# A change to a kernel

A Trainium2 kernel in raw Bass. Each change is traced through the code before it is run; then its result is given, and at the end why.

## The inputs

From the reference program:

~~~python
D_MODEL = 1024
BATCH = 1
SEQ = 256
DEPTH = 2
GRID_W = 64
CTX_LEN = 256
N_MIXERS = 2
N_ATTN_LAYERS = (DEPTH + N_MIXERS - 1) // N_MIXERS
N_LRU_LAYERS = DEPTH // N_MIXERS
HEAD_DIM = 64
N_HEADS = D_MODEL // HEAD_DIM
N_KV_HEADS = 4
GQA_GROUP = N_HEADS // N_KV_HEADS
WINDOW = 128
BLOCK = 128
ROPE_BASE = 10000.0
D_RNN = 1280
LRU_BLOCK_W = 256
N_LRU_BLOCKS = D_RNN // LRU_BLOCK_W
CONV_W = 4
CONV_LEFT = 2
LRU_C = 8.0
D_FF = 4 * D_MODEL
N_MOD = 6
EPS = 1e-6
NEG_INF = -1e30
DEPTH_2 = 1
N_Q_HEADS = 8
N_KV_HEADS_2 = 2
GQA_GROUP_2 = N_Q_HEADS // N_KV_HEADS_2
ATTN_W = N_Q_HEADS * HEAD_DIM
KV_W = N_KV_HEADS_2 * HEAD_DIM
Q_BLOCK = 128
ROPE_THETA = 10000.0
SSD_HEAD_DIM = 64
SSD_HEADS = 8
SSD_W = SSD_HEADS * SSD_HEAD_DIM
SSD_GROUPS = 2
HEADS_PER_GROUP = SSD_HEADS // SSD_GROUPS
D_STATE = 64
D_CONV = 7
CONV_CH = SSD_W + 2 * SSD_GROUPS * D_STATE
CHUNK = 128
SPLIT_SIZES = (ATTN_W, KV_W, KV_W, SSD_W, CONV_CH, 2 * SSD_HEADS, 2 * D_MODEL)
N_EXPERT_GROUPS = 4
def setup_inputs(seed=0):
    out = dict(first_inputs(seed))
    for name, value in second_inputs(seed + 1).items():
        if name != "x":
            out[name + "_2"] = value
    return out
def setup_inputs(seed=0):
    import zlib
    import numpy as np
    out = dict(_drawn_inputs(seed))
    spreads = {}
    factors = {'attn_sink': 8.0,
     'lru_conv_b': 2.769,
     'lru_b_a': 47.172,
     'lru_b_i': 23.423,
     'b_gate_2': 2.882,
     'q_norm_w_2': 8.0,
     'k_norm_w_2': 7.913,
     'conv_b_2': 3.245,
     'ssd_norm_w_2': 3.311,
     'b_router_group_2': 8.0,
     'b_router_expert_2': 20.876,
     'norm_ffn_w_2': 3.922}
    for name, (base, spread) in spreads.items():
        noise = np.random.default_rng([zlib.crc32(name.encode()), seed]).standard_normal(out[name].shape)
        drawn = base * np.exp(spread * noise) if base else spread * noise
        out[name] = __import__('jax').numpy.asarray(drawn.astype(out[name].dtype))
    for name, factor in factors.items():
        out[name] = (out[name] * factor).astype(out[name].dtype)
    return out
~~~

## The kernel

This version passes the check below. Parts that the changes do not touch are left out, as marked.

~~~python
import math
from contextlib import ExitStack
import numpy as np
import concourse.bass as bass
from concourse import mybir
from concourse.alu_op_type import AluOpType as ALU
ACT = mybir.ActivationFunctionType
F32 = mybir.dt.float32
F32R = mybir.dt.float32r
BF16 = mybir.dt.bfloat16
I32 = mybir.dt.int32
AX = mybir.AxisListType
ds = bass.ds
P = 128
D = 1024
KT = D // P
TX = 256
FF = 4096
HD = 64
# ... lines 20 to 30 left out
    def __init__(self, base, per=0, trips=1):
        self.base, self.per, self.trips = base, per, trips
    def at(self, lane):
        if self.per == 0:
            return self.base
        if lane.i is None:
            return self.base + self.per * (self.trips - 1)
        assert self.base > 0, "a wait on a register must stay positive"
        return lane.i * self.per + self.base
class Plan:
    def __init__(self, sem, psum):
        self.sem, self.psum = sem, psum
        self.uses = [0] * 8
        self.full = [0] * 8
# ... lines 45 to 50 left out
class Lane:
    def __init__(self, eng, name, plan):
        self.eng, self.name, self.plan, self.sem = eng, name, plan, plan.sem
        self.count = {}
        self.last = None
        self.i = None
        self.per, self.uper, self.unit_per, self.trips = {}, {}, 0, 1
        self.unit = 0
        self.ada = 0
    def at(self, name, value):
        v = value.at(self) if isinstance(value, Affine) else value
        assert not isinstance(v, int) or v > 0, (self.name, name, v)
        return self.sem(name), v
    def mark(self, name=None):
        name = name or self.name + "_step"
        c = self.count[name] = self.count.get(name, 0) + 1
        self.last = (name, Affine(c, self.per.get(name, 0), self.trips))
        return self.sem(name), 1
# ... lines 69 to 73 left out
        k, per = self.plan.uses[b], self.uper.get(b, 0) if self.i is not None else 0
# ... lines 75 to 77 left out
    def fill(self, key):
        pair = self.mark(f"bank{self.plan.entry[key]['b']}_full")
# ... lines 80 to 84 left out
        self.last = self.plan.freed(key)
# ... lines 86 to 88 left out
    def loop(self, trips, per, units=0, banks=None):
# ... lines 90 to 92 left out
        self.lane, self.trips, self.per, self.units, self.banks = lane, trips, per, units, banks
# ... lines 94 to 99 left out
        ln.per, ln.uper, ln.unit_per, ln.trips = self.per, self.banks, self.units, self.trips
# ... lines 101 to 123 left out
        ln.i, ln.per, ln.uper, ln.unit_per, ln.trips = None, {}, {}, 0, 1
        step = ln.name + "_step"
        ln.last = (step, Affine(ln.count.get(step, 0))) if ln.count.get(step) else None
def build(nc, x, c, ctx_in, c_ctx, ada_w, ada_b, norm_g, mlp_w1, mlp_w2, attn_w_qkv, attn_w_o, attn_sink,
# ... lines 128 to 132 left out
    with ExitStack() as stack:
# ... lines 134 to 138 left out
        def sem(name):
            if name not in sems:
                sems[name] = stack.enter_context(nc.semaphore(name))
            return sems[name]
# ... lines 143 to 148 left out
        hhi = sb("act_hi", [P, KT, 512], F32R)
        hlo = sb("act_lo", [P, KT, 512], F32R)
        fhi = sb("ff_hi", [P, 4, 512], F32R)
        flo = sb("ff_lo", [P, 4, 512], F32R)
        RING_PAIRS = [(t, q) for q in (2, 3, 0, 1) for t in ("weights_hi", "weights_lo")]
# ... lines 154 to 159 left out
        WORK = sb("work", [P, 11264])
        tbuf = sb("turn", [P, 2, 512])
# ... lines 162 to 170 left out
        colA = sb("col_scale", [P, KT, 2])
        colB = sb("col_shift", [P, KT, 2])
# ... lines 173 to 300 left out
        def split_hi(act, n=1):
            for _ in range(n):
                u, per = act.unit, unit_step(act)
                if act.i is None and u >= CAP.get("act", TOTAL[0] - 12 * NEXP):
                    return
                if u >= NRING:
                    act.eng.wait_ge(*act.at(USED, Affine(u - NRING + 1, per)))
                act.eng.wait_ge(*act.at(*landed(act, u)))
                act.eng.activation(whi[u % NRING][:], landing(act, u)[:], ACT.Copy).then_inc(sem("hi_ready"), 1)
                act.unit += 1
        def split_lo(dve, n=1):
            for _ in range(n):
                u, per = dve.unit, unit_step(dve)
                if dve.i is None and u >= CAP.get("dve", TOTAL[0] - 12 * NEXP):
                    return
                if u >= NRING:
                    dve.eng.wait_ge(*dve.at(USED, Affine(u - NRING + 1, per)))
                dve.eng.wait_ge(*dve.at("hi_ready", Affine(u + 1, per)))
                dve.eng.tensor_tensor(wlo[u % NRING][:], landing(dve, u)[:],
                                      whi[u % NRING][:].bitcast(F32), ALU.subtract).then_inc(sem("lo_ready"), 1)
                dve.unit += 1
# ... lines 322 to 331 left out
        def unit_end(pe, ins, key=None):
            ins.then_inc(sem(USED), 1)
            pe.last = (USED, Affine(pe.unit, unit_step(pe), pe.trips))
            if key is not None:
                plan.entry[key]["full"] = pe.last
# ... lines 337 to 341 left out
            return m
        NORMS = ["n0", "n0b", "n1", "n1b", "n2", "n3"]
# ... lines 344 to 359 stand in the diff
        def part_src(tag, part, d):
            w = P * len(PARTS[tag][part])
            per = KT // len(TURN_BANKS[tag][part])
            return psum[TURN_BANKS[tag][part][d // per]][:, (d % per) * w:(d % per) * w + w]
        def squared_at(tag, tt, n):
            return sem("tile_y_square"), (0 if tag == "n0b" else 8) + 2 * tt + n + 1
        def turn_pe(pe, tag, part, xn_of):
            tiles = PARTS[tag][part]
            per = KT // len(TURN_BANKS[tag][part])
            for d in range(KT):
                bank = TURN_BANKS[tag][part][d // per]
                if d % per == 0 and plan.uses[bank]:
                    pe.eng.wait_ge(*pe.bank_free(bank))
                ps = part_src(tag, part, d)
                for j, tt in enumerate(tiles):
                    if d == 0:
                        pe.eng.wait_ge(*tile_at(tag, "xn", tt))
                    m = pe.eng.transpose(ps[:, j * P:(j + 1) * P], xn_of(tt)[:, d * P:(d + 1) * P], ident[:])
                m.then_inc(*pe.mark("turned_pe"))
        def turn_act(act, tag, part, shift):
            cols, who = part_cols(tag, part), part if len(PARTS[tag][part]) == 2 else 0
            per = KT // len(TURN_BANKS[tag][part])
            for d in range(KT):
                if d % per == 0:
                    act.eng.wait_ge(*turned_at(tag, "pe", part, d + per - 1))
                ps = part_src(tag, part, d)
                if not shift:
# ... lines 387 to 402 stand in the diff
                                              ALU.subtract)
                else:
                    i = dve.eng.scalar_tensor_tensor(out=hlo[:, d, cols], in0=part_src(tag, part, d),
                                                     scalar=colA[:, d, 0:1], in1=hhi[:, d, cols].bitcast(F32),
                                                     op0=ALU.mult, op1=ALU.subtract)
                i.then_inc(*dve.mark("turned_lo"))
        def y_stats_act(act, tt, halves, name):
# ... lines 410 to 414 left out
            bias = cc[:, 28:29]
            if len(halves) == 2:
                bias = cc[:, 29:30]
                act.eng.activation(bias, cc[:, 2 * tt:2 * tt + 1], ACT.Identity, scale=1.0 / D,
                                   bias=cc[:, 28:29]).then_inc(*act.mark())
                act.eng.wait_ge(*act.own())
            last = 2 * tt + len(halves) - 1
            act.eng.activation(cc[:, 8 + tt:9 + tt], cc[:, last:last + 1], ACT.Sqrt, scale=1.0 / D,
                               bias=bias).then_inc(*act.mark("tile_" + name))
        def x_stats_act(act, tt, ready, junk):
# ... lines 425 to 427 left out
            act.eng.activation(cc[:, 20 + tt:21 + tt], cc[:, 16 + tt:17 + tt], ACT.Sqrt, scale=1.0 / D,
                               bias=cc[:, 28:29]).then_inc(*act.mark("tile_x_root"))
        def x_new_dve(dve, tag, tt, T):
            dve.eng.wait_ge(*tile_at(tag, "y_root", tt))
            dve.eng.reciprocal(cc[:, 12 + tt:13 + tt], cc[:, 8 + tt:9 + tt]).then_inc(*dve.mark())
            dve.eng.wait_ge(*dve.own())
            dve.eng.scalar_tensor_tensor(out=XC[:, tt, :], in0=T, scalar=cc[:, 12 + tt:13 + tt], in1=XC[:, tt, :],
                                         op0=ALU.mult, op1=ALU.add).then_inc(*dve.mark("tile_x"))
            dve.eng.wait_ge(*dve.own())
        def xn_dve(dve, tag, tt, xn):
            dve.eng.wait_ge(*tile_at(tag, "x_root", tt))
            dve.eng.reciprocal(cc[:, 24 + tt:25 + tt], cc[:, 20 + tt:21 + tt]).then_inc(*dve.mark())
            dve.eng.wait_ge(*dve.own())
            dve.eng.tensor_scalar(xn, XC[:, tt, :], cc[:, 24 + tt:25 + tt], None, ALU.mult).then_inc(*dve.mark("tile_xn"))
# ... lines 442 to 471 left out
        def ring_before(p):
            pair = RING_PAIRS[ada_buf(p) - 6][1]
            return max(u for u in range(12) if u % NRING // 2 == pair) + 1
        def ada_load(g, first, end):
            for p in range(first, end):
                pair, k = p // 8, p % 8
# ... lines 478 to 482 left out
                g.dma_start(ada_in[ada_buf(p)][:], ada_w[pair // 3, k * P:(k + 1) * P,
                                                         (pair % 3) * 2048:(pair % 3) * 2048 + 2048]).then_inc(
# ... lines 485 to 510 left out
        def first_cols_pe(pe, half, bank):
# ... lines 512 to 516 left out
            m.then_inc(*pe.fill(("ada0", half, "cols")))
            plan.entry[("ada", 0, "cols")] = plan.entry[("ada0", half, "cols")]
        def first_ada_act(act, half):
            act.eng.wait_ge(*act.filled(("ada0", half)))
            if half:
                act.eng.wait_ge(*act.filled(("ada0", 0, "cols")))
            act.eng.activation(ada_m[:, 0:256], plan.bank(("ada0", half))[:, 0:256],
                               ACT.Copy).then_inc(*act.free(("ada0", half)))
        def first_ada_dve(dve, half):
            dve.eng.wait_ge(*dve.filled(("ada0", half, "cols")))
# ... lines 527 to 529 left out
            for w in range(2):
                for m in range(2):
                    dst = MC[:, 0, m, d0:d0 + 4, w].rearrange("p (q j) -> p q j", q=2)
                    bias = params[:, 0, m * 8 + d0:m * 8 + d0 + 4].rearrange("p (q j) -> p q j", q=2)
# ... lines 534 to 544 left out
        def ada_pe(pe, bank, n=1):
            for _ in range(n):
# ... lines 547 to 549 left out
                pair, k = p // 8, p % 8
# ... lines 551 to 575 left out
        def ada_dve(dve, pair):
# ... lines 577 to 580 left out
            bias = params[:, 0, layer * 48 + m0 * 8:layer * 48 + m0 * 8 + 16].rearrange("p (q j) -> p q j", q=4)
# ... lines 582 to 608 left out
        def mlp_pe(pe, tag, ntt):
            T = ntt * P
# ... lines 611 to 639 left out
        def mlp_act(act, tag, ntt, nsplit):
            T = ntt * P
            for m in range(4):
# ... lines 643 to 646 left out
                act.eng.activation(tbuf[:, m % 2, 0:T], ps[:, 0:T], ACT.Relu).then_inc(*act.free((tag, "h", m)))
                act.eng.wait_ge(*act.own())
                act.eng.activation(fhi[:, m, 0:T], tbuf[:, m % 2, 0:T], ACT.Square).then_inc(*act.mark(tag + "_m"))
                split_hi(act, nsplit)
            split_hi(act, 4)
        def mlp_dve(dve, tag, ntt, Y, nsplit):
            T = ntt * P
            for m in range(4):
# ... lines 655 to 658 left out
                dve.eng.tensor_tensor(flo[:, m, 0:T], tbuf[:, m % 2, 0:T],
                                      fhi[:, m, 0:T].bitcast(F32), ALU.subtract).then_inc(*dve.mark(tag + "_f"))
# ... lines 661 to 671 left out
        def ff_at(group, what, n):
            names = list(FF)
            return sem(f"ff_{what}"), sum(FF[g] for g in names[:names.index(group)]) + n
# ... lines 675 to 693 left out
        def hidden_act(act, group, idx, tag, part, m, cols):
            act.eng.wait_ge(*act.filled((tag, part, m)))
            if idx >= 2:
                act.eng.wait_ge(*ff_at(group, "lo", idx - 1))
            act.eng.activation(tbuf[:, m % 2, cols], psum[m][:, cols], ACT.Relu).then_inc(*act.free((tag, part, m)))
            act.eng.wait_ge(*act.own())
            act.eng.activation(fhi[:, m, cols], tbuf[:, m % 2, cols], ACT.Square).then_inc(*act.mark("ff_hi"))
        def hidden_dve(dve, group, idx, m, cols):
# ... lines 702 to 705 left out
            dve.eng.tensor_tensor(flo[:, m, cols], tbuf[:, m % 2, cols], fhi[:, m, cols].bitcast(F32),
                                  ALU.subtract).then_inc(*dve.mark("ff_lo"))
        def mlp_first_y_pe(pe, tag, group, ntt):
            for n in range(2):
                for fp in range(2):
                    wh, wl = unit_begin(pe, (2, 512))
                    for tt in range(ntt):
# ... lines 713 to 717 left out
                        for f in range(2):
                            half = 2 * tt // ntt
                            if n == 0 and 2 * tt % ntt == 0 and FF[group] >= 4 * half + 4:
                                pe.eng.wait_ge(*ff_at(group, "lo", 4 * half + 2 * fp + f + 1))
# ... lines 722 to 727 left out
        def mlp_first_y_dve(dve, tag, ntt, Y, splits):
            for n in range(2):
                for tt in range(ntt):
                    key = (tag, "y", n, tt)
                    dve.eng.wait_ge(*dve.filled(key))
                    dve.eng.tensor_copy(Y[:, tt, n * 512:n * 512 + 512], plan.bank(key)[:]).then_inc(*dve.free(key))
                    split_lo(dve, splits[n] if tt == ntt - 1 else 0)
            dve.eng.wait_ge(*dve.own())
        def mlp_last_y_pe(pe, tag, group, tt, views, u0, f0, last):
            for n in range(2):
# ... lines 738 to 741 left out
                for fp in range(2):
# ... lines 743 to 745 left out
                    for f in range(2):
                        if n == 0:
                            pe.eng.wait_ge(*ff_at(group, "lo", f0 + 2 * fp + f + 1))
                        tok = slice(tt * P, (tt + 1) * P)
                        mm = three(pe, psum[bank][:], wh[:, f, :], wl[:, f, :], fhi[:, 2 * fp + f, tok],
                                   flo[:, 2 * fp + f, tok], fp == 0 and f == 0, fp == 1 and f == 1, False)
                    if last:
# ... lines 753 to 760 stand in the diff
                i.then_inc(*dve.free((tag, "yl", n, tt)))
                dve.eng.wait_ge(*dve.own())
        def y_gated_dve(dve, T, Y, row):
            dve.eng.tensor_tensor(T, Y, row, ALU.mult).then_inc(*dve.mark())
# ... lines 765 to 776 left out
        FOUR, TWO = [0, 1, 2, 3], [0, 1]
# ... lines 778 to 784 left out
        Y4, Y2 = work(0, 4, D), work(0, 2, D)
        rows_a, rows_b, rows_1 = work(0, 2, D), work(8192, 2, D), work(4096, 2, D)
        gated_a, xn_a = work(2048, 2, D), work(6144, 2, D)
        gated_b = work(6144, 2, D)
# ... lines 789 to 801 left out
        R, I, SUM, GT = work(0, 4, 512), work(2048, 4, 512), work(5120, 10, TX), work(7680, 10, TX)
# ... lines 803 to 957 left out
        def _(t):
# ... lines 959 to 1102 left out
            u0, views = pe.unit, []
            for tt in FOUR:
                for n in range(2):
# ... lines 1106 to 1111 left out
                    for kq in range(4):
# ... lines 1113 to 1116 left out
                        for kk in range(2):
                            k = 2 * kq + kk
                            m = three(pe, psum[bank][:], wh[:, kk, :], wl[:, kk, :], hhi[:, k, tok], hlo[:, k, tok],
                                      k == 0, k == KT - 1, False)
                        if tt == 3:
                            release(pe, m, u0 + 4 * n + kq, ("wo", n, tt) if kq == 3 else None)
                        elif kq == 3:
                            m.then_inc(*pe.fill(("wo", n, tt)))
                if tt == 2:
                    turn_pe(pe, "n0b", 0, lambda tt: xn_a[:, tt % 2, :])
# ... lines 1127 to 1136 stand in the diff
                                  part == 1, u0 + m)
            XTOK, CTOK = slice(0, TX), slice(TX, 512)
            first_hidden("m0f", "n0b", (XTOK, CTOK), lambda: turn_pe(pe, "n0b", 1, lambda tt: xn_a[:, tt % 2, :]))
            mlp_first_y_pe(pe, "m0f", "m0_first", 4)
            mlp_loop(pe, "m0", 4, 6, 8, lambda i: mlp_pe(pe, "m0", 4))
            u0, hviews, yviews = pe.unit, [], []
            def last_hidden(part, m):
                if part == 0:
                    hviews.append(unit_begin(pe, (KT, P)))
                hidden_pe(pe, "m0l", part, m, hviews, CTOK if part else XTOK, None, part == 1, u0 + m)
# ... lines 1147 to 1149 left out
            for tt in (0, 1):
                mlp_last_y_pe(pe, "m0l", "m0_last", tt, yviews, u0 + 4, 0, False)
            for m in (1, 2, 3):
                last_hidden(1, m)
# ... lines 1154 to 1164 stand in the diff
                            t.wait_ge(*turned_at("n1", "lo", 0, max(k, 1)))
                        mm = three(pe, ps[:, m * TX:m * TX + TX], wh[:, k, :], wl[:, k, :], hhi[:, k, 0:TX],
                                   hlo[:, k, 0:TX], k == 0 and m == 0, k == KT - 1, True)
                    unit_end(pe, mm, ("gelu", n) if m else None)
            def lru_rec(n):
                for m in (0, 1):
# ... lines 1171 to 1174 left out
                    for k in range(KT):
                        if n == 0 and m == 0:
                            t.wait_ge(*turned_at("n1", "lo", 1, k))
# ... lines 1178 to 1180 left out
            def lru_gates(n):
                t.wait_ge(sem("u_split"), 2 * n + 2)
                for kind, b0 in (("a", 4), ("i", 0)):
                    wh, wl = unit_begin(pe, (2, 2, 256))
                    for md in range(4):
# ... lines 1186 to 1191 left out
                            mm = three(pe, ps[:], wh[:, d, k, m * P:m * P + P], wl[:, d, k, m * P:m * P + P], uh, ul,
                                       k == 0, k == 1, True)
                        if md < 3:
# ... lines 1195 to 1202 stand in the diff
                    lru_rec(n + 1)
                    if n:
                        lru_gelu(n + 1)
                lru_gates(n)
            def lru_out_mm(n, tt, kp, wh, wl):
                for kk in range(2):
# ... lines 1209 to 1211 left out
                    yh, yl = rnn_tile(hhi, k), rnn_tile(hlo, k)
# ... lines 1213 to 1228 left out
            u0, views = pe.unit, []
            for tt in TWO:
                for n in range(2):
                    if tt == 0:
                        views.append(unit_begin(pe, (2, 512)))
                    mm = lru_out_mm(n, tt, RB - 1, *views[n])
                    if tt:
                        release(pe, mm, u0 + n, ("lo", n, tt))
# ... lines 1237 to 1248 stand in the diff
            for m in range(4):
                hviews.append(unit_begin(pe, (KT, P)))
                hidden_pe(pe, "m1l", 0, m, hviews, XTOK, None, True, u0 + m)
            for tt in TWO:
                mlp_last_y_pe(pe, "m1l", "m1_last", tt, yviews, u0 + 4, 0, tt == 1)
            turn_pe(pe, "n2", 0, lambda tt: Y2[:, tt, :])
            def tok_major(key, units, shape, banks, srch, srcl, kts, cols=512, ready=None):
                k = 0
                for u in range(units):
                    wh, wl = unit_begin(pe, shape)
                    for tt in TWO:
# ... lines 1260 to 1263 left out
                        for kk in range(shape[0]):
# ... lines 1265 to 1267 left out
                            last = k + kk == kts - 1
# ... lines 1269 to 1275 left out
            def by_tile(key, units, banks, srch, srcl, ready, between=None):
                u0, views = pe.unit, []
# ... lines 1278 to 1662 left out
        def _(s):
# ... lines 1664 to 1673 left out
            norm_act(act, "n0", PAIRS, xn0, lambda g: (sem(("x_in", "ctx_in")[g]), 16))
# ... lines 1675 to 1680 left out
            for d in range(KT):
# ... lines 1682 to 1688 left out
                for w in range(2):
                    i = s.activation(tbuf[:, d % 2, w * 256:w * 256 + 256], ps[:, w * 256:w * 256 + 256], ACT.Identity,
                                     scale=colA[:, d, w:w + 1], bias=colB[:, d, w:w + 1])
# ... lines 1692 to 1724 left out
            for h in range(33):
                if h < 32:
# ... lines 1727 to 1731 left out
                    for i in range(2):
                        s.wait_ge(*act.filled(("S", h, i)))
                        ps = plan.bank(("S", h, i))
                        s.activation(prob[h % 3][:, i, 0:nk], ps[:, 0:nk], ACT.Exp, bias=sm[:, 0, at + i:at + i + 1],
                                     scale=HD ** -0.5,
# ... lines 1737 to 1754 left out
                if h == 31:
                    s.wait_ge(sem("lam_abs"), 1)
                    s.activation(scr[:, 1, 0:20], scr[:, 0, 0:20], ACT.Exp, scale=-1.0).then_inc(*act.mark("lam_exp"))
# ... lines 1758 to 1767 left out
            def x_stats(tag, tt, junk):
                x_stats_act(act, tt, tile_at(tag, "x", tt), junk)
            def sum_stats(tag, tt, Y):
                y_stats_act(act, tt, [(act.freed((tag, "yl", 1, tt)), Y[:, tt, :], spare.rearrange("p a b -> p (a b)"))],
                            "y_root")
            for tt in (0, 1):
                wo_stats(tt)
# ... lines 1775 to 1783 stand in the diff
            split_hi(act, 2)
            for m in (1, 2, 3):
                hidden_act(act, "m0_first", m, "m0f", 0, m, slice(0, TX))
            split_hi(act, 2)
            turn_act(act, "n0b", 1, True)
# ... lines 1789 to 1800 left out
            sum_stats("m0l", 0, Y4)
            split_hi(act, 1)
            x_stats("n1", 0, Y4[:, 0, :])
            sum_stats("m0l", 1, Y4)
            last_hidden(5, 1, 1)
            x_stats("n1", 1, Y4[:, 1, :])
            for m in (2, 3):
                last_hidden(4 + m, 1, m)
# ... lines 1809 to 1819 stand in the diff
                             ACT.Gelu_apprx_tanh).then_inc(*act.free(("gelu", n)))
            turn_act(act, "n1", 1, True)
            lru_gelu(0)
            lru_gelu(1)
            def lru_a(n):
                for m in (0, 1):
# ... lines 1826 to 1830 left out
                    s.activation(U[n % 2][:, m, :], ps[:], ACT.Identity, scale=params[:, 2, 20 + c:21 + c],
                                 bias=params[:, 2, 40 + c:41 + c]).then_inc(*act.mark("tap0"))
# ... lines 1833 to 1835 left out
            def lru_b(n):
                for m, kind, dst, col in ((0, "a", R, 50), (0, "i", I, 70), (1, "a", R, 50), (1, "i", I, 70)):
                    if n and kind == "a":
                        s.wait_ge(sem("lru_sum"), 2 * n - 1 + m)
                    for md in (2 * m, 2 * m + 1):
# ... lines 1841 to 1843 left out
                        s.activation(dst[:, md, :], ps[:], ACT.Sigmoid,
                                     bias=params[:, 2, col + c:col + c + 1]).then_inc(*act.free((kind, n, md)))
                s.wait_ge(*act.own())
                s.wait_ge(sem("coef"), 1)
                for md in range(4):
                    c = (md % 2) * 10 + 2 * n + md // 2
                    s.activation(A[:, md, :], R[:, md, :], ACT.Exp, scale=coef[:, c:c + 1]).then_inc(*act.mark("lru_decay"))
                s.wait_ge(*act.own())
                for md in range(4):
                    c = (md % 2) * 10 + 2 * n + md // 2
                    s.activation(R[:, md, :], R[:, md, :], ACT.Tanh, scale=ncoef[:, c:c + 1]).then_inc(*act.mark())
# ... lines 1855 to 1865 left out
            spread_act(act, "g1b", rows_1[:, 1:2, :], 1)
            split_hi(act, 2)
# ... lines 1868 to 1877 stand in the diff
                split_hi(act, 2 if m == 3 else 1)
            split_hi(act, 2)
            mlp_loop(act, "m1", 2, 6, 8, lambda i: mlp_act(act, "m1", 2, 1))
# ... lines 1881 to 1894 stand in the diff
            def gates_out(n):
                for tt in TWO:
# ... lines 1897 to 1919 left out
            def xbc_tap(m):
                s.wait_ge(*act.filled(("xbc", m)))
                ps = plan.bank(("xbc", m))
                s.activation(xbt(m), ps[:, 0:TX], ACT.Identity, scale=params[:, 3, 18 + m:19 + m],
                             bias=params[:, 1, 100 + m:101 + m]).then_inc(*act.mark("tap0_2"))
# ... lines 1925 to 1940 left out
            for b in range(5):
# ... lines 1942 to 1949 left out
                for hh in range(4):
                    s.wait_ge(*act.filled(("S2", b, hh // 2)))
                    ps = plan.bank(("S2", b, hh // 2))
                    i = s.activation(prob2[:, hh, :], ps[:, (hh % 2) * 256:(hh % 2) * 256 + 256], ACT.Exp,
                                     bias=sm[:, 0, hh:hh + 1], scale=HD ** -0.5, accum_out=sm[:, 1, hh:hh + 1])
# ... lines 1955 to 1959 left out
                if b == 0:
                    s.wait_ge(sem("dt_abs"), 1)
                    s.activation(scr[:, 1, 0:32], scr[:, 0, 0:32], ACT.Exp, scale=-1.0).then_inc(*act.mark())
# ... lines 1963 to 1985 left out
            for it in range(2):
# ... lines 1987 to 1990 left out
                s.activation(rstd[:, it:it + 1], ss[:, it:it + 1], ACT.Sqrt, scale=1.0 / 512,
                             bias=cc[:, 28:29]).then_inc(*act.mark("ssd_sd"))
            for d in range(4):
# ... lines 1994 to 1997 left out
                s.activation(tbuf[:, d % 2, 0:TX], ps[:, 0:TX], ACT.Copy,
                             scale=params[:, 1, 96 + d:97 + d]).then_inc(*act.free(("turns", d)))
            split_hi(act, 6)
            for d in range(KT):
# ... lines 2002 to 2006 left out
                s.activation(tbuf[:, d % 2, 0:TX], ps[:, 0:TX], ACT.Copy).then_inc(*act.free(("turnm", d)))
# ... lines 2008 to 2010 left out
            s.wait_ge(*norm_at("n3", "col", 1))
# ... lines 2012 to 2076 left out
        def _(v):
            dve = Lane(v, "dve", plan)
            def cols(layer, first, gain_row, name):
# ... lines 2080 to 2114 left out
            for d in range(KT):
# ... lines 2116 to 2120 left out
                v.tensor_tensor(hlo[:, d, :], tbuf[:, d % 2, :], hhi[:, d, :].bitcast(F32),
                                ALU.subtract).then_inc(*dve.mark("norm_h"))
# ... lines 2123 to 2182 left out
            for h in range(34):
# ... lines 2184 to 2212 left out
                if h >= 3 and h % 2:
# ... lines 2214 to 2219 left out
                    v.tensor_copy(hhi[:, chunks, tok], ov).then_inc(*dve.mark())
                    v.wait_ge(*dve.own())
                    v.tensor_tensor(hlo[:, chunks, tok], ov, hhi[:, chunks, tok].bitcast(F32),
                                    ALU.subtract).then_inc(*dve.free(("O", b)))
# ... lines 2224 to 2232 left out
            def wo_gated(tt):
                for n in range(2):
                    v.wait_ge(*dve.freed(("g0a", tt // 2, n)))
                    v.wait_ge(*squared_at("n0b", tt, n))
# ... lines 2237 to 2239 left out
                v.wait_ge(*dve.own())
            for tt in (0, 1):
                wo_gated(tt)
# ... lines 2243 to 2252 stand in the diff
            xn_dve(dve, "n0b", 3, xn_a[:, 1, :])
            split_lo(dve, 2)
            for m in (1, 2, 3):
                hidden_dve(dve, "m0_first", m, m, slice(0, TX))
            split_lo(dve, 2)
            turn_dve(dve, "n0b", 1, True)
# ... lines 2259 to 2272 left out
            for hi, w, lo in ((wdt_hi, wdt, wdt_lo), (wrt_hi, wrt, wrt_lo)):
                v.tensor_copy(hi[:], w[:]).then_inc(*dve.mark())
                v.wait_ge(*dve.own())
                v.tensor_tensor(lo[:], w[:], hi[:].bitcast(F32), ALU.subtract).then_inc(*dve.mark())
# ... lines 2277 to 2284 left out
            def last_sum(tt):
                y_added_dve(dve, "m0l", tt, Y4)
                for half in range(2):
                    v.wait_ge(*dve.freed(("g0b", tt // 2, half)))
                y_gated_dve(dve, gated_b[:, tt % 2, :], Y4[:, tt, :], rows_b[:, tt // 2, :])
# ... lines 2290 to 2294 left out
            last_sum(0)
            split_lo(dve, 1)
            x_new_dve(dve, "n1", 0, gated_b[:, 0, :])
            last_sum(1)
            last_hidden(5, 1, 1)
            x_new_dve(dve, "n1", 1, gated_b[:, 1, :])
            xn_dve(dve, "n1", 0, Y4[:, 0, :])
            xn_dve(dve, "n1", 1, Y4[:, 1, :])
            for m in (2, 3):
# ... lines 2304 to 2315 stand in the diff
            def conv_taps(ps, dst, col, taps, centre, seqs, key):
                src = ps[:, 0:seqs * TX].rearrange("p (s t) -> p s t", s=seqs)
# ... lines 2318 to 2330 left out
            def lru_conv(n):
                for m in (0, 1):
# ... lines 2333 to 2341 left out
                    v.tensor_tensor(flo[:, o, :], U[n % 2][:, m, :], fhi[:, o, :].bitcast(F32),
                                    ALU.subtract).then_inc(*dve.mark("u_split"))
# ... lines 2344 to 2373 left out
            def lru_out(k):
# ... lines 2375 to 2378 left out
                v.tensor_copy(rnn_tile(hhi, k), SUM[:, k, :]).then_inc(*dve.mark())
                v.wait_ge(*dve.own())
                v.tensor_tensor(rnn_tile(hlo, k), SUM[:, k, :], rnn_tile(hhi, k).bitcast(F32),
                                ALU.subtract).then_inc(*dve.mark("lru_y"))
# ... lines 2383 to 2397 left out
            def lo_gated(tt):
                for n in range(2):
                    v.wait_ge(*dve.freed(("g1a", 0, n)))
                    v.wait_ge(*squared_at("n1b", tt, n))
                    v.tensor_tensor(Y2[:, tt, n * 512:n * 512 + 512], plan.bank(("lo", n, tt))[:],
                                    rows_1[:, 0, n * 512:n * 512 + 512], ALU.mult).then_inc(*dve.free(("lo", n, tt)))
                v.wait_ge(*dve.own())
# ... lines 2405 to 2413 stand in the diff
                split_lo(dve, 2 if m == 3 else 1)
            mlp_first_y_dve(dve, "m1f", 2, Y2, (1, 1))
            v.tensor_copy(colA[:, :, 0], params[:, 1, 64:72]).then_inc(*dve.mark("norm_col"))
# ... lines 2417 to 2421 left out
            v.tensor_tensor(bias_rows[32:64, :], ada_m[32:64, :], spare_r[32:64, :].bitcast(F32),
                            ALU.subtract).then_inc(*dve.mark("bias_split"))
            v.wait_ge(sem("tri"), 2)
# ... lines 2425 to 2447 stand in the diff
            v.tensor_copy(colA[:, :, 0], params[:, 1, 72:80]).then_inc(*dve.mark("norm_col"))
            v.wait_ge(*dve.own())
# ... lines 2450 to 2479 left out
            for m in range(6):
                if m == 2:
                    split_lo(dve, 4)
                if m == 4:
# ... lines 2484 to 2491 left out
                    v.scalar_tensor_tensor(out=scr[:, 0, 0:32], in0=scr[:, 4, 0:32], scalar=2.0,
                                           in1=scr[:, 0, 0:32], op0=ALU.mult, op1=ALU.subtract).then_inc(*dve.mark("dt_abs"))
# ... lines 2494 to 2499 left out
            for b in range(5):
# ... lines 2501 to 2536 left out
                if b == 1:
# ... lines 2538 to 2548 left out
                    v.tensor_tensor(dta_lo[:], dta, dta_hi[:].bitcast(F32), ALU.subtract).then_inc(*dve.mark("dta"))
# ... lines 2550 to 2878 left out
            g.wait_ge(*tile_at("n1b", "x", 0))
# ... lines 2880 to 2950 left out
~~~

## The check

Each version is built for the chip and then run in the instruction-level simulator with its race detector on. The run must end, and the outputs must be finite and agree with the reference within bounds. A version can fail by a data race, a semaphore race, a deadlock, NaN or inf, wrong values, a read of memory that it has not written, or a refusal by the build. The simulator fills memory that was never written with NaN and refuses most reads of bytes that still belong to an earlier tile.

## Change 1, to the kernel above

~~~diff
--- before.py
+++ after.py
@@ -344,16 +344,17 @@
         def norm_at(tag, what, n):
             return sem(f"norm_{what}"), n + (NORMS.index(tag) if what == "col" else 0)
         PAIRS, SINGLES = [(0, 1), (2, 3)], [(0,), (1,)]
-        PARTS = {"n0b": PAIRS, "n1": PAIRS, "n1b": SINGLES, "n2": SINGLES, "n3": SINGLES}
+        PARTS = {"n0b": PAIRS, "n1": PAIRS, "n1b": [(0, 1)], "n2": SINGLES, "n3": SINGLES}
         TURN_BANKS = {"n0b": ([0, 1, 2, 3], [4, 5, 6, 7]), "n1": ([0, 1, 2, 3], [4, 5, 6, 7]),
-                      "n1b": ([0, 1, 2, 3], [4, 6]), "n2": ([0, 1, 2, 3], [0, 1, 2, 3]),
+                      "n1b": ([0, 1, 2, 3],), "n2": ([0, 1, 2, 3], [0, 1, 2, 3]),
                       "n3": ([4, 5, 6, 7], [2, 3])}
         def tile_at(tag, what, tt):
             names = list(PARTS)
             ahead = sum(len(PARTS[t]) * len(PARTS[t][0]) for t in names[:names.index(tag)])
             return sem(f"tile_{what}"), ahead + tt + 1
         def turned_at(tag, what, part, d):
-            return sem(f"turned_{what}"), 16 * list(PARTS).index(tag) + KT * part + d + 1
+            ahead = sum(len(PARTS[t]) for t in list(PARTS)[:list(PARTS).index(tag)])
+            return sem(f"turned_{what}"), KT * (ahead + part) + d + 1
         def part_cols(tag, part):
             tiles = PARTS[tag][part]
             return slice(tiles[0] * P, (tiles[-1] + 1) * P)
@@ -387,16 +388,28 @@
                     act.eng.activation(hhi[:, d, cols], ps, ACT.Copy,
                                        scale=colA[:, d, 0:1]).then_inc(*act.mark("turned_hi"))
                     continue
-                act.eng.activation(hhi[:, d, cols], ps, ACT.Identity, scale=colA[:, d, who:who + 1],
-                                   bias=colB[:, d, who:who + 1]).then_inc(*act.mark())
+                i = act.eng.activation(hhi[:, d, cols], ps, ACT.Identity, scale=colA[:, d, who:who + 1],
+                                       bias=colB[:, d, who:who + 1])
+                if d % 2:
+                    i.then_inc(*act.mark("turned_hi"))
+                    continue
+                i.then_inc(*act.mark())
                 if d >= 2:
                     act.eng.wait_ge(*turned_at(tag, "lo", part, d - 2))
                 act.eng.activation(tbuf[:, d % 2, cols], ps, ACT.Identity, scale=colA[:, d, who:who + 1],
                                    bias=colB[:, d, who:who + 1]).then_inc(*act.mark("turned_hi"))
         def turn_dve(dve, tag, part, shift):
-            cols = part_cols(tag, part)
+            cols, who = part_cols(tag, part), part if len(PARTS[tag][part]) == 2 else 0
             per = KT // len(TURN_BANKS[tag][part])
             for d in range(KT):
+                if shift and d % 2 == 0:
+                    odd = d + 1
+                    dve.eng.wait_ge(*turned_at(tag, "pe", part, odd - odd % per + per - 1))
+                    dve.eng.tensor_scalar(tbuf[:, 1, cols], part_src(tag, part, odd), colA[:, odd, who:who + 1],
+                                          colB[:, odd, who:who + 1], ALU.mult, ALU.add).then_inc(*dve.mark())
+                    odd_ready = dve.last
+                elif shift:
+                    dve.eng.wait_ge(*dve.at(*odd_ready))
                 dve.eng.wait_ge(*turned_at(tag, "hi", part, d if shift else d - d % per + per - 1))
                 if shift:
                     i = dve.eng.tensor_tensor(hlo[:, d, cols], tbuf[:, d % 2, cols], hhi[:, d, cols].bitcast(F32),
@@ -753,8 +766,10 @@
                         release(pe, mm, u0 + 2 * n + fp, (tag, "yl", n, tt) if fp else None)
                     elif fp:
                         mm.then_inc(*pe.fill((tag, "yl", n, tt)))
-        def y_added_dve(dve, tag, tt, Y):
+        def y_added_dve(dve, tag, tt, Y, between=None):
             for n in range(2):
+                if n and between:
+                    between()
                 dve.eng.wait_ge(*dve.filled((tag, "yl", n, tt)))
                 dst = Y[:, tt, n * 512:n * 512 + 512]
                 i = dve.eng.tensor_tensor(dst, dst, plan.bank((tag, "yl", n, tt))[:], ALU.add)
@@ -1127,10 +1142,10 @@
             def first_hidden(tag, turn, cols, between):
                 u0, views = pe.unit, []
                 for part in range(2):
-                    if part:
-                        between()
                     for m in range(4):
                         if part == 0:
+                            if m == 3:
+                                between()
                             views.append(unit_begin(pe, (KT, P)))
                         hidden_pe(pe, tag, part, m, views, cols[part],
                                   (lambda k: turned_at(turn, "lo", part, max(k, 1))) if m == 0 else None,
@@ -1154,11 +1169,13 @@
             turn_pe(pe, "n1", 0, lambda tt: Y4[:, tt, :])
             for tt in (2, 3):
                 mlp_last_y_pe(pe, "m0l", "m0_last", tt, yviews, u0 + 4, 4, tt == 3)
-            def lru_gelu(n):
+            def lru_gelu(n, between=None):
                 if plan.uses[n % 2]:
                     t.wait_ge(*pe.bank_free(n % 2))
                 ps = pe.take(("gelu", n), n % 2)
                 for m in (0, 1):
+                    if m and between:
+                        between()
                     wh, wl = unit_begin(pe, (KT, P))
                     for k in range(KT):
                         if n == 0 and m == 0:
@@ -1195,8 +1212,7 @@
                             mm.then_inc(*pe.fill((kind, n, md)))
                     unit_end(pe, mm, (kind, n, 3))
             lru_gelu(0)
-            lru_gelu(1)
-            turn_pe(pe, "n1", 1, lambda tt: Y4[:, tt, :])
+            lru_gelu(1, lambda: turn_pe(pe, "n1", 1, lambda tt: Y4[:, tt, :]))
             lru_rec(0)
             for n in range(RB):
                 if n + 1 < RB:
@@ -1237,12 +1253,11 @@
                     else:
                         mm.then_inc(*pe.fill(("lo", n, tt)))
             turn_pe(pe, "n1b", 0, lambda tt: xn_a[:, tt, :])
-            turn_pe(pe, "n1b", 1, lambda tt: xn_a[:, tt, :])
             u0, hviews = pe.unit, []
             for m in range(4):
                 hviews.append(unit_begin(pe, (KT, P)))
                 hidden_pe(pe, "m1f", 0, m, hviews, XTOK,
-                          (lambda k: turned_at("n1b", "lo", 1, max(k, 1))) if m == 0 else None, True, u0 + m)
+                          (lambda k: turned_at("n1b", "lo", 0, max(k, 1))) if m == 0 else None, True, u0 + m)
             mlp_first_y_pe(pe, "m1f", "m1_first", 2)
             mlp_loop(pe, "m1", 2, 6, 8, lambda i: mlp_pe(pe, "m1", 2))
             u0, hviews, yviews = pe.unit, [], []
@@ -1775,9 +1790,10 @@
                 x_stats("n0b", tt, xn_a[:, tt, :])
             s.wait_ge(*norm_at("n0b", "col", 1))
             turn_act(act, "n0b", 0, True)
+            split_hi(act, 2)
             wo_stats(2)
+            split_hi(act, 2)
             x_stats("n0b", 2, xn_a[:, 0, :])
-            split_hi(act, 4)
             wo_stats(3)
             hidden_act(act, "m0_first", 0, "m0f", 0, 0, slice(0, TX))
             x_stats("n0b", 3, xn_a[:, 1, :])
@@ -1809,11 +1825,13 @@
             split_hi(act, 1)
             s.wait_ge(*norm_at("n1", "col", 1))
             turn_act(act, "n1", 0, True)
+            sum_stats("m0l", 2, Y4)
+            split_hi(act, 1)
+            x_stats("n1", 2, Y4[:, 2, :])
+            split_hi(act, 1)
+            sum_stats("m0l", 3, Y4)
+            x_stats("n1", 3, Y4[:, 3, :])
             split_hi(act, 2)
-            for tt in (2, 3):
-                sum_stats("m0l", tt, Y4)
-                x_stats("n1", tt, Y4[:, tt, :])
-                split_hi(act, 1)
             def lru_gelu(n):
                 s.wait_ge(*act.filled(("gelu", n)))
                 s.activation(GT[:, 2 * n:2 * n + 2, :].rearrange("p a b -> p (a b)"), plan.bank(("gelu", n))[:],
@@ -1868,10 +1886,10 @@
             for tt in TWO:
                 y_stats_act(act, tt, [(act.filled(("lo", n, tt)), plan.bank(("lo", n, tt))[:], spare[:, n, :])
                                       for n in range(2)], "y_root")
+            for tt in TWO:
                 x_stats("n1b", tt, xn_a[:, tt, :])
             s.wait_ge(*norm_at("n1b", "col", 1))
             turn_act(act, "n1b", 0, True)
-            turn_act(act, "n1b", 1, True)
             split_hi(act, 3)
             for m in range(4):
                 hidden_act(act, "m1_first", m, "m1f", 0, m, slice(0, TX))
@@ -1881,14 +1899,15 @@
             for m in range(4):
                 hidden_act(act, "m1_last", m, "m1l", 0, m, slice(0, TX))
                 split_hi(act, 1)
+            split_hi(act, 1)
             sum_stats("m1l", 0, Y2)
-            split_hi(act, 2)
+            split_hi(act, 1)
             x_stats("n2", 0, Y2[:, 0, :])
-            sum_stats("m1l", 1, Y2)
-            x_stats("n2", 1, Y2[:, 1, :])
             split_hi(act, 1)
             s.wait_ge(*norm_at("n2", "col", 1))
             turn_act(act, "n2", 0, False)
+            sum_stats("m1l", 1, Y2)
+            x_stats("n2", 1, Y2[:, 1, :])
             split_hi(act, 1)
             turn_act(act, "n2", 1, False)
             split_hi(act, 4)
@@ -2243,10 +2262,11 @@
                 x_new_dve(dve, "n0b", tt, gated_a[:, tt, :])
                 xn_dve(dve, "n0b", tt, xn_a[:, tt, :])
             turn_dve(dve, "n0b", 0, True)
+            split_lo(dve, 2)
             wo_gated(2)
             x_new_dve(dve, "n0b", 2, gated_a[:, 0, :])
+            split_lo(dve, 2)
             xn_dve(dve, "n0b", 2, xn_a[:, 0, :])
-            split_lo(dve, 4)
             wo_gated(3)
             x_new_dve(dve, "n0b", 3, gated_a[:, 1, :])
             hidden_dve(dve, "m0_first", 0, 0, slice(0, TX))
@@ -2304,12 +2324,16 @@
                 last_hidden(4 + m, 1, m)
             split_lo(dve, 1)
             turn_dve(dve, "n1", 0, True)
-            split_lo(dve, 2)
-            for tt in (2, 3):
-                last_sum(tt)
-                x_new_dve(dve, "n1", tt, gated_b[:, tt % 2, :])
-                xn_dve(dve, "n1", tt, Y4[:, tt, :])
-                split_lo(dve, 1)
+            last_sum(2)
+            split_lo(dve, 1)
+            x_new_dve(dve, "n1", 2, gated_b[:, 0, :])
+            split_lo(dve, 1)
+            last_sum(3)
+            xn_dve(dve, "n1", 2, Y4[:, 2, :])
+            x_new_dve(dve, "n1", 3, gated_b[:, 1, :])
+            split_lo(dve, 1)
+            xn_dve(dve, "n1", 3, Y4[:, 3, :])
+            split_lo(dve, 1)
             turn_dve(dve, "n1", 1, True)
             cols(1, 3, 2, "norm_col")
             v.wait_ge(*dve.own())
@@ -2405,9 +2429,9 @@
             for tt in TWO:
                 lo_gated(tt)
                 x_new_dve(dve, "n1b", tt, Y2[:, tt, :])
+            for tt in TWO:
                 xn_dve(dve, "n1b", tt, xn_a[:, tt, :])
             turn_dve(dve, "n1b", 0, True)
-            turn_dve(dve, "n1b", 1, True)
             split_lo(dve, 3)
             for m in range(4):
                 hidden_dve(dve, "m1_first", m, m, slice(0, TX))
@@ -2425,23 +2449,23 @@
             v.tensor_copy(TRIr[:], TRI0).then_inc(*dve.mark("tri"))
             v.wait_ge(*dve.own())
             mlp_loop(dve, "m1", 2, 6, 8, lambda i: mlp_dve(dve, "m1", 2, Y2, 1))
-            def last_sum_1(tt):
-                y_added_dve(dve, "m1l", tt, Y2)
+            def last_sum_1(tt, between=None):
+                y_added_dve(dve, "m1l", tt, Y2, between)
                 for half in range(2):
                     v.wait_ge(*dve.freed(("g1b", 0, half)))
                 y_gated_dve(dve, gated_b[:, tt, :], Y2[:, tt, :], rows_1[:, 1, :])
             for m in range(4):
                 hidden_dve(dve, "m1_last", m, m, slice(0, TX))
                 split_lo(dve, 1)
-            last_sum_1(0)
-            split_lo(dve, 2)
+            last_sum_1(0, lambda: split_lo(dve, 1))
             x_new_dve(dve, "n2", 0, gated_b[:, 0, :])
+            split_lo(dve, 1)
+            xn_dve(dve, "n2", 0, Y2[:, 0, :])
             last_sum_1(1)
-            xn_dve(dve, "n2", 0, Y2[:, 0, :])
+            turn_dve(dve, "n2", 0, False)
             x_new_dve(dve, "n2", 1, gated_b[:, 1, :])
             split_lo(dve, 1)
             xn_dve(dve, "n2", 1, Y2[:, 1, :])
-            turn_dve(dve, "n2", 0, False)
             split_lo(dve, 1)
             turn_dve(dve, "n2", 1, False)
             v.wait_ge(*dve.own())
~~~

### Trace

1. Hunks, in order.
- `PARTS`/`TURN_BANKS`: n1b becomes one 256-column part on banks 0-3. `turned_at` sums the actual parts.
- `turn_act`: odd d writes only `hhi`, marked `turned_hi`. `turn_dve`: DVE computes the odd `tbuf[:, 1, cols]` from PSUM with `colA`, `colB`.
- `y_added_dve`: a `between` hook.
- PE: `first_hidden` turns part 1 before unit m == 3. `lru_gelu(1)` turns n1 part 1 between its two units. n1b's second turn is removed, and the hidden wait names part 0.
- ACT and DVE: splits, statistics and normalisation are reordered for n0b, n1, n1b and n2.

2. Counts in `turned_at`. Parts are n0b 2, n1 2, n1b 1. The bases are 0, 16, 32, then 40 for n2 and 56 for n3. Each turn marks `turned_pe` and `turned_lo` 8 times. `turned_hi` rises once per d, from `tbuf` on even d and from `hhi` on odd d. The total after n1b is 40, which matches. `tile_at` gives n1b 1*2 = 2 tiles, as 2*1 did.

3. n1b's PSUM shape. `per` = 8/4 = 2 and w = 256, so `part_src` takes columns 0-255 and 256-511 of one bank, exactly 2 KiB. Hidden m = 0 waits `turned_at("n1b", "lo", 0, max(k, 1))`, so bank 0 is overwritten only after d = 0 and 1 are consumed. Before m = 1, k = 7 has been waited for, which covers banks 1-3. `who` is 0 for a single part, and both tiles used column 0 before.

4. Operands of the new DVE instruction. `tensor_scalar(tbuf, part_src, colA, colB, mult, add)` has one PSUM tensor input, an SBUF output and two fp32 [P, 1] scalars. That is legal. `colA` and `colB` are filled under the norm-column marks before the turn; `cols` is partly left out, but printed DVE own-waits in `x_new_dve` and `xn_dve` stand between for n0b. The rounding difference from ACT's affine is at fp32 level.

5. `tbuf[:, 1]` hazards. At d = 0 DVE writes slot 1 for odd = 1, then lo(0) reads slot 0 after hi(0). At d = 1 it waits `dve.at(*odd_ready)`, so its own write has landed, and also hi(1), which orders `hhi[:, 1]`. At d = 2 it writes slot 1 for odd = 3 behind its own read in lo(1), on a strict FIFO engine. ACT no longer writes slot 1 here. Hidden m = 3 of n0b part 0 uses columns 0-255 while turn part 1 uses 256-511; in addition DVE passed the `ff_hi` wait after ACT's Square. No fault in this buffer.

6. Progress inside a turn. ACT goes hi(0), hi(1), then hi(2)'s `tbuf` write waits for lo(0). DVE needs only hi(0) for lo(0). The middle trip, d = 4, waits lo(2), which needs hi(2). The last trip, d = 6, waits lo(4), and hi(7) is free. There is no cycle.

7. Do ACT and DVE now touch one PSUM bank at once? For n0b part 0, d = 0 and d = 1 both lie in bank 0, at columns 0-255 and 256-511. ACT starts on
`act.eng.wait_ge(*turned_at(tag, "pe", part, d + per - 1))`, value 2, and reads d = 0 twice and d = 1 once. DVE at d = 0 computes `odd - odd % per + per - 1` = 1 - 1 + 1 = 1, so it waits for the same `turned_pe` value 2 and at once reads d = 1 of bank 0. Its `turned_hi` wait comes only after that read. Nothing makes ACT wait for DVE, or DVE for ACT, around it.

8. Could another line order the two? DVE's earlier `xn_dve` waits concern the transposed input, before the PE finished. ACT's `lo` wait at d = 2 protects later banks from running far ahead, but comes after ACT's bank 0 reads of d = 0 and 1. For d = 2, DVE waits `turned_pe` 4 and reads bank 1, column half d = 3; ACT reads d = 2 in bank 1 under `turned_pe` 4 as well. At d = 6 the pair is bank 3 again under 8. So all four banks have unordered accesses.

9. Is read against read a fault? The Trainium skill's PSUM page says two engines on the same bank and quadrant raise `PSUM_COLLISION`, ScalarE read with VectorE read included, even on disjoint columns, and that colliding readers mostly receive wrong data. Both operands here cover all 128 partitions, so every quadrant is shared. The unchanged non-shift branch fits that rule: DVE waits `d - d % per + per - 1` on `turned_hi`, ACT's last read in the bank, although lo(d) needs only hi(d). `wo_gated` likewise waits `squared_at` before its read. The new read has no such wait. Whether the simulator's detector names two reads is not visible in the code; that is the remaining doubt.

10. PE reorder in `first_hidden`. The turn of part 1 uses banks 4-7 while hidden uses psum 0-3. It needs xn(2) and xn(3). ACT has split 4 units by then, and `hidden_act(0)` needs only m = 0 filled, which PE issued earlier. The early splits may wait for units released during `wo` at tt == 3; the bank choice there is left out, so it is not judged.

11. `lru_gelu(1)`: m = 0 accumulates in bank 1, the turn writes banks 4-7, m = 1 continues. ACT splits 1 + 1 + 2 = 4 before the second turn and DVE 1 + 1 + 1 + 1 = 4, equal to the old 2 + 1 + 1. xn(2) is written after `last_sum(3)`, which writes only `Y4[:, 3]` and `gated_b[:, 1]`.

12. n1b order: both y roots, then both x statistics. `x_new_dve(0)` needs only y_root(0), so `lo_gated(1)` follows it without a cycle. n2: xn(0) precedes `last_sum_1(1)`, the PE turn follows its tt = 1 matmuls, then ACT and DVE turn. ACT's x_stats(1) waits for x_new(1), which follows `turn_dve` and needs y_root(1), marked after `turn_act`. The order closes. Splits on ACT are 1 + 1 + 1 before the turn; DVE makes 2 and its third after, which only delays PE units behind the turn.

13. Weighing. Counts, `tbuf` ordering and the visible reorders hold. The one fault is DVE's odd PSUM read, released by the same count as ACT's reads of that bank. It is met first in n0b part 0, bank 0, and repeats in n1 and n1b. The forecast is a PSUM bank conflict, unless two reads go unreported.

Verdict before the run: it fails with a data race (chance of passing: 36 in 100).

### Result

The version failed with a data race.

~~~text
PsumBankConflict: PSUM bank conflict (core 0): Activation READ(bank0) and the earlier DVE READ(bank0) both use PSUM bank 0, partitions 0-31, and nothing orders them: the earlier instruction is DVE instruction #414 and engine Activation is only synchronized with DVE instructions through #413.
Prior Instruction I-11362 : DVE TensorScalarPtr wait:S[turned_pe]>=2 out=[dt.float32@turn_set+512:[[1024, 128], [1, 256]]] in=[dt.float32@bank0_set+256:[[512, 128], [1, 256]], dt.float32@col_scale_set+2:[[16, 128], [1, 1]], dt.float32@col_shift_set+2:[[16, 128], [1, 1]]] op0=AluOpType.mult reverse0=False op1=AluOpType.add reverse1=False apply_transpose=False is_tensor_scalar_addr=False is_scalar_tensor_tensor=False is_tensor_tensor_scan=False negate_second_output=False  update:S[dve_step]++1
Current Instruction I-8540 : ACT Activation wait:S[turned_pe]>=2 out=[dt.float32r@act_hi_set:[[4096, 128], [1, 256]]] in=[dt.float32@bank0_set:[[512, 128], [1, 256]], dt.float32@col_shift_set:[[16, 128], [1, 1]], dt.float32@col_scale_set:[[16, 128], [1, 1]], 0] func=ActivationFunctionType.Identity  update:S[act_step]++1
~~~

## Trying a fix

Steps 7 to 9 found it: instruction #414, I-11362, is DVE's `tensor_scalar` over bank0 columns from 256, I-8540 is ACT's read of bank0, and both wait only for `turned_pe` 2. The repair must release DVE by ACT's last `turned_hi` in that bank. The one line serves the n0b, n1 and n1b turns.

~~~diff
--- before.py
+++ after.py
@@ -405,5 +405,5 @@
                 if shift and d % 2 == 0:
                     odd = d + 1
-                    dve.eng.wait_ge(*turned_at(tag, "pe", part, odd - odd % per + per - 1))
+                    dve.eng.wait_ge(*turned_at(tag, "hi", part, odd - odd % per + per - 1))
                     dve.eng.tensor_scalar(tbuf[:, 1, cols], part_src(tag, part, odd), colA[:, odd, who:who + 1],
                                           colB[:, odd, who:who + 1], ALU.mult, ALU.add).then_inc(*dve.mark())
~~~

With `per` 2, DVE now waits for hi(d + 1), which follows all three ACT reads of the bank, and that mark itself follows `turned_pe`. hi(0) and hi(1) need no lo, and hi(2) needs only lo(0), so the turn still advances. PE reuse stays behind `turned_lo`. A shifted turn with `per` 4 would deadlock, but n3's calls likely pass no shift. The reordered splits, whose units are partly left out, are the remaining risk. Chance of passing: 85 in 100.

The patched version failed with a data race.

~~~text
RaceCondition: Single-core race (core 0)
WRITE(turn) without proper synchronization with prior op READ(turn) which is DVE instruction #416, but this WRITE is only synchronized with DVE instructions through #415.
Prior Instruction I-11367 : DVE TensorTensor wait:S[turned_hi]>=2 out=[dt.float32r@act_lo_set+512:[[4096, 128], [1, 256]]] in=[dt.float32@turn_set+512:[[1024, 128], [1, 256]], dt.float32@act_hi_set+512:[[4096, 128], [1, 256]]] op=AluOpType.subtract  update:S[turned_lo]++1
[cut]
~~~

### A second try, on top of the first

The bank conflict is gone; a second fault that it hid shows, and step 5 wrongly cleared it by FIFO order. The message is cut before the current instruction. The prior one, I-11367, is #416: lo(1), reading `tbuf` slot 1 (`turn_set+512`). #414 was the write for odd = 1 and #415 lo(0). At d = 2 the `tensor_scalar` for odd = 3, likely the cut writer, refills slot 1. Its wait for hi(3) brings only lo(0), which ACT awaited before hi(2). The change made DVE this slot's writer without awaiting its own read. The repair must wait for lo(d - 1); `dve.own()` names that mark for every even d from 2. At d = 0 it also covers the last marked step, so all three shifted turns are served.

~~~diff
--- before.py
+++ after.py
@@ -406,4 +406,5 @@
                     odd = d + 1
                     dve.eng.wait_ge(*turned_at(tag, "hi", part, odd - odd % per + per - 1))
+                    dve.eng.wait_ge(*dve.own())
                     dve.eng.tensor_scalar(tbuf[:, 1, cols], part_src(tag, part, odd), colA[:, odd, who:who + 1],
                                           colB[:, odd, who:who + 1], ALU.mult, ALU.add).then_inc(*dve.mark())
~~~

At d = 2, 4 and 6 `dve.last` is the preceding `turned_lo`, so slot 1 is refilled only after its read completed. The awaited instruction is already issued on DVE and depends on nothing later, so no cycle or new count arises. At d = 0 `dve.last` is likely set by the earlier marked work. What remains is a third hidden fault in the reordered statistics, splits or PE turns, parts of which are left out. Chance of passing: 80 in 100.

The patched version passed the check.

The run confirms that the two waits together remove both reported faults; the patched version was not run on a chip. The patch cures them but ends DVE's overlap with ACT's reads of the same bank. The change's split of work and its reorders stay. The waits at d = 2, 4 and 6 close the slot fault. The `dve.own()` wait at d = 0 was not tested alone. The body of `own()` is left out, so what the wait names rests on its use elsewhere.

## Why change 1 failed

The deciding rule is in the first message and in the Trainium skill's PSUM page: two engines in one bank and 32-partition quadrant collide, two reads and disjoint columns included. So a chip would be harmed when the reads overlap: an error status and mostly wrong data (not run here). Before the change, ACT alone read PSUM in a shifted turn, so `turned_pe` released one reader of the bank only.

The second fault has another rule: the check wants a DVE compute instruction that overwrites a buffer ordered behind the completion of the earlier read, also when that read is DVE's own. A place in DVE's queue does not count as that order; a wait on the reader's mark does. Whether a chip would be harmed by this second fault is not shown here. Before the change, ACT filled both slots of `tbuf` behind `act.eng.wait_ge(*turned_at(tag, "lo", part, d - 2))`. The change kept that wait for the even d and gave the new DVE writer of slot 1 none.

The trace in hindsight. The forecast was right, and by the true cause. Step 7 decided it, and steps 8 and 9 hold: no other wait orders the reads, and the read-against-read rule applies. The open doubt of step 9, whether the detector reports two reads, is settled: it does. Step 5 is false where it lets a strict FIFO engine order DVE's refill of slot 1 behind its own read and finds no fault in this buffer. The second run names that read; its writer is cut from the message and is inferred to be the refill, which the pass with the added wait bears out. Step 13 is false for the same reason where it says that `tbuf` ordering holds and calls the PSUM read the one fault. Left-out lines carry part of step 4 (when `colA` and `colB` are filled), of step 5 (the `ff_hi` wait in `hidden_dve`), of step 3 (the per-k wait in `hidden_pe`) and of step 10 (the banks of `wo`). The trace named no second fault. The patched version keeps the reorders of steps 10 to 12 and passes.

To carry over. When part of a PSUM evacuation moves from ScalarE to VectorE, check that no bank and quadrant is read by both with only one producer count between them: two such reads need an order even in disjoint columns, or a split by bank or by quadrant. Check too that the new writer of a reused buffer is ordered behind the completion of the last read of it, its own engine's read included.
